# A change to a kernel

A Trainium2 kernel in raw Bass. Each change is traced through the code before it is run; then its result is given, and at the end why.

## The inputs

From the reference program:

~~~python
D_MODEL = 1024
BATCH = 1
SEQ = 1024
DEPTH = 2
DEC_BATCH = 8
DEC_SEQ = 8
PAST_LEN = 2048
PAGE_SIZE = 128
N_EVEN = (DEPTH + 1) // 2
N_ODD = DEPTH // 2
HEAD_DIM = 64
NSA_HEADS = 8
NSA_KV_HEADS = 2
NSA_GROUP = NSA_HEADS // NSA_KV_HEADS
CMP_BLOCK = 64
SEL_BLOCK = CMP_BLOCK
CMP_HIDDEN = 64
SEL_TOPK = 16
NSA_WINDOW = 512
SEL_FORCE = 1.0e4
SSM_HEADS = 8
SSM_HEAD_DIM = 64
SSM_D_INNER = SSM_HEADS * SSM_HEAD_DIM
SSM_GROUPS = 2
SSM_STATE = 128
SSM_CONV = 4
SSM_CHUNK = 128
SSM_CONV_DIM = SSM_D_INNER + 2 * SSM_GROUPS * SSM_STATE
SWA_HEADS = 16
SWA_KV_HEADS = 2
SWA_GROUP = SWA_HEADS // SWA_KV_HEADS
SWA_WINDOW = 128
FFN_HIDDEN = -(-8 * D_MODEL // (3 * 256)) * 256
Q_BLK = 128
RMS_EPS = 1e-6
NSA_WIDTH = NSA_HEADS * HEAD_DIM
NSA_KV_WIDTH = 2 * NSA_KV_HEADS * HEAD_DIM
EVEN_SPLITS = (NSA_WIDTH, NSA_KV_WIDTH, NSA_KV_WIDTH, NSA_KV_WIDTH, 3 * NSA_HEADS, SSM_D_INNER, SSM_CONV_DIM, SSM_HEADS)
EVEN_PROJ = sum(EVEN_SPLITS)
F32 = jnp.float32
~~~

The reference program's inputs, by name, type and shape:

~~~text
x_prompt: float32 [1, 1024, 1024]
x_sample: float32 [8, 8, 1024]
cache_nsa_cmp_kv: float32 [1, 160, 128, 2, 2, 64]
cache_nsa_slc_kv: float32 [1, 160, 128, 2, 2, 64]
state_nsa_win_kv: float32 [1, 8, 512, 2, 2, 64]
state_ssm: float32 [1, 8, 8, 64, 128]
state_ssm_conv: float32 [1, 8, 3, 1024]
state_swa_kv: float32 [1, 8, 128, 2, 2, 64]
page_table: int32 [8, 16]
norm_mix: float32 [2, 1024]
norm_ffn: float32 [2, 1024]
norm_final: float32 [1024]
w_in_even: float32 [1, 1024, 2848]
w_out_even: float32 [1, 1024, 1024]
cmp_pe_k: float32 [1, 64, 64]
cmp_w1_k: float32 [1, 64, 64, 64]
cmp_w2_k: float32 [1, 64, 64]
cmp_pe_v: float32 [1, 64, 64]
cmp_w1_v: float32 [1, 64, 64, 64]
cmp_w2_v: float32 [1, 64, 64]
ssm_conv_w: float32 [1, 4, 1024]
ssm_conv_b: float32 [1, 1024]
ssm_dt_bias: float32 [1, 8]
ssm_a_log: float32 [1, 8]
ssm_d: float32 [1, 8]
ssm_norm: float32 [1, 512]
w_in_odd: float32 [1, 1024, 1280]
w_out_odd: float32 [1, 1024, 1024]
swa_sinks: float32 [1, 16]
w_gate_up: float32 [2, 1024, 5632]
w_down: float32 [2, 2816, 1024]
~~~

## The kernel

This version passes the check below. Parts that the changes do not touch are left out, as marked.

~~~python
from contextlib import ExitStack
import numpy as np
import concourse.bass as bass
from concourse import mybir
F32 = mybir.dt.float32
F32R = mybir.dt.float32r
I32 = mybir.dt.int32
ALU = mybir.AluOpType
ACT = mybir.ActivationFunctionType
AX_X = mybir.AxisListType.X
P = 128
HALF = 64
D_MODEL = 1024
KC = D_MODEL // P
SEQ = 1024
NB = 8
DL = 8
TS = NB * DL
T = SEQ + TS
PT = SEQ // P
NT = PT + 1
PAST = 2048
PAGE = 128
NPAGE = PAST // PAGE
ALLPAGES = NB * NPAGE
HD = 64
G = 2
R0 = 4
R1 = 8
BLK = 64
NCB = PAST // BLK
PCB = SEQ // BLK
TOPK = 16
WIN0 = 512
WIN1 = 128
SH = 8
# ... lines 37 to 49 left out
SLOTS = 3
KVW = 3 * 256
KVG = KVW + 24
COL_KV = 512
COL_Z = COL_KV + KVG
COL_X = COL_Z + SX
COL_DT = COL_X + 1024
XPAD = CONV - 1
# ... lines 58 to 64 stand in the diff
def slopes(n):
    return 2.0 ** (-8.0 * np.arange(1, n + 1) / n)
def constants():
    f = np.float32
    c = {}
    p = np.arange(P)
# ... lines 71 to 75 left out
    dw = dist[:, SEQ - WIN0 - P:]
    c["bias_win"] = np.stack([np.where((dw >= 0) & (dw <= WIN0), -s0[g * R0] * dw, NEG) for g in range(G)], 1)
# ... lines 78 to 80 left out
    tc = np.arange(PT)[None, :, None] * P + p[:, None, None] - ((np.arange(PCB) + 1) * BLK - 1)[None, None]
# ... lines 82 to 85 left out
    b2, g, r, t = p // 64, p // 32 % 2, p // 8 % 4, p % 8
    sl = s0[g * R0 + r]
    c["dec_off"] = sl[:, None] * np.arange(BLK)[None]
    c["dec_blk"] = -sl[:, None] * (PAST + t[:, None] - BLK * np.arange(NCB)[None])
    dw = WIN0 + t[:, None] - np.arange(WIN0)[None]
    c["dec_win"] = np.where(dw <= WIN0, -sl[:, None] * dw, NEG)
    c["dec_cmp"] = -sl[:, None] * (PAST + t[:, None] - ((np.arange(NCB) + 1) * BLK - 1)[None])
    j = np.arange(TS)
    bp = np.arange(NB // 2)
    own = (j // DL)[None, None] == (2 * bp[None, :, None] + b2[:, None, None])
    dn = t[:, None, None] - (j % DL)[None, None]
    c["dec_new"] = np.where(own & (dn >= 0), -sl[:, None, None] * dn, NEG)
    q = 64 * b2 + 32 * g + t
    c["over_heads"] = (q[:, None] == q[None, :]) * 1.0
    c["earlier"] = np.broadcast_to(np.arange(NCB)[None, :] < np.arange(NCB)[:, None], (P, NCB, NCB)) * 1.0
    c["tok_rows"] = ((j[:, None, None]) == (DL * (2 * bp[None, :, None] + b2[None, None]) + t[None, None])) * 1.0
# ... lines 102 to 104 left out
    dw = WIN1 + t[:, None] - np.arange(WIN1)[None]
    c["swa_buf"] = np.where(dw <= WIN1, -sl1[:, None] * dw, NEG)
# ... lines 107 to 120 left out
INPUTS = ["x_prompt", "x_sample", "cache_nsa_cmp_kv", "cache_nsa_slc_kv", "state_nsa_win_kv", "state_ssm",
# ... lines 122 to 135 left out
        self.engine, self.sem, self.n = engine, sem, 0
# ... lines 137 to 140 left out
def build(nc, d, const):
    ctx = ExitStack()
    with ctx:
# ... lines 144 to 146 left out
        def sem(name):
            if name not in sems:
                sems[name] = ctx.enter_context(nc.semaphore(name))
            return sems[name]
        x0, h0, kv0, q0, z0, b0, w0 = 0, 8704, 17408, 24536, 28888, 33240, 42160
# ... lines 152 to 165 left out
        def at(start, *shape, parts=P):
            size = int(np.prod(shape))
            v = arena[0:parts, start:start + size]
            if len(shape) == 2:
                v = v.rearrange("p (a b) -> p a b", a=shape[0])
            if len(shape) == 3:
                v = v.rearrange("p (a b c) -> p a b c", a=shape[0], b=shape[1])
            if len(shape) == 4:
                v = v.rearrange("p (a b c e) -> p a b c e", a=shape[0], b=shape[1], c=shape[2])
            return v
# ... lines 176 to 197 left out
        peb = sb("peb", [P, 2])
# ... lines 199 to 206 left out
        table = sb("table", [1, ALLPAGES], I32)
        dtok = sb("dtok", [P, NT, 16])
        small = sb("small", [P, 64])
        ps = ctx.enter_context(nc.psum_tensor("ps", [P, 8, 512], F32))
        stage_end = sem("stage_end")
        w_split = sem("w_split")
        w_ready = [sem(f"w_ready{s}") for s in range(SLOTS)]
# ... lines 214 to 222 left out
        cmp_pages = d["cache_nsa_cmp_kv"][0].rearrange("n p a g e -> n p (a g e)")
        slc_pages = d["cache_nsa_slc_kv"][0].rearrange("n p a g e -> n p (a g e)")
# ... lines 225 to 243 left out
        PROJ0 = len(panels)
        def out_panel0(m):
            src = d["w_out_even"][0]
# ... lines 247 to 252 left out
        def out_panel1(m):
            src = d["w_out_odd"][0]
# ... lines 255 to 280 left out
        total = [0] * SLOTS
        for n, p in enumerate(panels):
            total[n % SLOTS] += 16 * len(p(wp[0]))
            w_count.append(total[n % SLOTS])
        class Engine:
            def __init__(self, e, ns, chain):
                self.e, self.ns, self.stage, self.panel, self.seen = e, ns, 0, 0, [0, 0]
                self.chain = Chain(e, sem(f"chain_{chain}"))
                self.count = {}
            def end_stage(self, name):
                assert STAGES[self.stage] == name, name
                self.stage += 1
                self.ns.drain().then_inc(stage_end, 1)
                self.e.wait_ge(stage_end, 4 * self.stage)
# ... lines 295 to 298 left out
            def next_panel(self):
                n = self.panel
                self.panel += 1
                self.e.wait_ge(w_ready[n % SLOTS], w_count[n])
                return wp[n % SLOTS]
            def free_panel(self, semaphore, value):
                panel_done.append((semaphore, value))
# ... lines 306 to 311 left out
            def unit_wait(self, s):
                self.seen[s] += 1
                self.e.wait_ge(unit_ready[s], self.seen[s])
        def f32(x):
            return x.bitcast(F32)
# ... lines 317 to 327 stand in the diff
        hv = [at(h0 + i * T, 1, T, parts=SH)[:, 0] for i in range(6)]
        conv_in = at(h0 + 6 * T, 1, 1024, parts=NB * XPAD)[:, 0]
        conv_out = at(h0 + 7 * T, 1, 1024, parts=(NB + 1) * XPAD)[:, 0]
        rows84 = at(x0, 1, P, parts=84)[:, 0]
        sinkx = at(x0 + P, 1, P, parts=1)[:, 0]
        cst = sqr[:].rearrange("p a b -> p (a b)")
        causal, causal8 = cst[:, 0:128], cst[0:TS, 128:192]
        own_seq, last_tok = cst[0:TS, 192:200], cst[0:TS, 200:264]
        m_seg = at(b0, SH, P)
        m_eac = at(b0 + 1024, SH, P)
        m_cb = at(b0 + 2048, G, P)
        m_xdt = at(b0 + 2304, SH, HD)
        m_xw = at(b0 + 2816, SH, HD)
# ... lines 341 to 344 left out
        m_bd = [at(b0 + g * 1024, NB, SN, parts=TS) for g in range(G)]
        conv_pack = cst[:, 264:264 + XC * 27].rearrange("p (c k) -> p c k", c=XC)
        free_b = b0 + R0 * T
        loads = {
            "setup_in": [(ident[:], const["ident"]),
                         (rows84[0:16], d["norm_mix"].rearrange("l (c p) -> (l c) p", p=P)),
                         (rows84[16:32], d["norm_ffn"].rearrange("l (c p) -> (l c) p", p=P)),
                         (rows84[32:40], d["norm_final"].rearrange("(c p) -> c p", p=P)),
                         (rows84[40:44], d["ssm_norm"][0].rearrange("(c p) -> c p", p=P)),
                         (rows84[44:76], d["ssm_conv_w"][0].rearrange("k (c p) -> (k c) p", p=P)),
                         (rows84[76:84], d["ssm_conv_b"][0].rearrange("(c p) -> c p", p=P)),
# ... lines 356 to 360 left out
            "table_in": [(table[:], d["page_table"].rearrange("b n -> (b n)").rearrange("(a n) -> a n", a=1))],
        }
        block = ctx.enter_context(nc.Block())
        def load(e, name, after=None):
            if after:
                e.wait_ge(stage_end, END[after])
            for dst, src in loads[name]:
                e.dma_start(dst, src).then_inc(sem(name), 16)
        def loaded(e, name):
            e.wait_ge(sem(name), 16 * len(loads[name]))
        def setup_pe(pe, E):
            loaded(pe, "setup_in")
            pe.wait_ge(sem("ones_set"), 1)
            nc.tensor.transpose(ps[:, 0, 0:84], rows84, ident[0:84, 0:84])
# ... lines 375 to 377 left out
            nc.tensor.matmul(ps[:, 1, 0:1], sinkx, ones[0:1, 0:1], start=True, stop=True)\
                .then_inc(sem("setup_mm"), 1)
        def setup_dve(dve, E):
            nc.vector.memset(ones[:], 1.0).then_inc(sem("ones_set"), 1)
            nc.vector.memset(eps_c[:], EPS)
            loaded(dve, "setup_in")
            nc.vector.tensor_copy(sinkx.rearrange("p (h t) -> p h t", t=DL),
# ... lines 385 to 388 left out
            for h2 in range(2):
                half = slice(h2 * HD, (h2 + 1) * HD)
                nc.vector.tensor_copy(d_col[half, :], ps[half, 0, 144 + h2:152:2])
            nc.vector.tensor_copy(sink_col[:], ps[:, 1, 0:1])
        def setup_act(act, E):
# ... lines 394 to 437 stand in the diff
                        half = slice(b * HD, (b + 1) * HD)
                        rhs = hid[half, kv].rearrange("p (n g) -> p n g", g=G)[:, :, g]
                        mm = nc.tensor.matmul(ps[g * HD:(g + 1) * HD, 4 + 2 * kv + b, 0:ALLPAGES], w2[half, kv], rhs,
                                              start=True, stop=True)
            mm.then_inc(sem("blocks_mm"), 1)
            pe.wait_ge(sem("blocks_out"), 1)
            for b in range(NB):
                mm = nc.tensor.transpose(ps[0:NCB, b // 4, (b % 4) * P:(b % 4 + 1) * P], vcT[:, b * NCB:(b + 1) * NCB],
# ... lines 446 to 459 stand in the diff
                nc.vector.tensor_copy(kcT[:].rearrange("p (n b) -> p n b", b=2)[:, :, b], ps[:, 4 + b, 0:ALLPAGES])
                mm = nc.vector.tensor_copy(vcT.rearrange("p (n b) -> p n b", b=2)[:, :, b], ps[:, 6 + b, 0:ALLPAGES])
            mm.then_inc(sem("blocks_out"), 1)
            dve.wait_ge(sem("blocks_mm"), 2)
            for h in range(2):
                nc.vector.tensor_copy(vc[:, 4 * h:4 * h + 4, :], ps[0:NCB, h].rearrange("p (b c) -> p b c", b=4))
        def tile_n(i):
            return P if i < PT else TS
        def load_sp(sp):
            sp.wait_ge(stage_end, END["cache"])
            for i in range(NT):
                if i >= 2:
                    sp.wait_ge(sem("x_used"), i - 1)
                src = d["x_prompt"][0, i * P:(i + 1) * P] if i < PT else d["x_sample"].rearrange("b t n -> (b t) n")
                sp.dma_start(xin[i % 2][0:tile_n(i)], src).then_inc(sem(f"x_in{i % 2}"), 16)
# ... lines 475 to 492 left out
        def load_act(act, E):
            for i in range(NT):
                n = tile_n(i)
                act.wait_ge(sem("x_used"), i + 1)
                nc.scalar.copy(xT[:, 4:8, i * P:i * P + n],
# ... lines 498 to 500 left out
        def norm_pe(pe, E, N):
            for c in range(0, N["n"], 2):
                pe.wait_ge(sem("norm_pair"), E.after("norm_pair") + 1)
                for s, (a, b) in enumerate(SPLIT):
# ... lines 505 to 508 left out
        def norm_act(act, E, N):
            for c in range(N["n"]):
                nc.scalar.activation(N["sq"](c), N["src"](c), ACT.Square).then_inc(sem("norm_sq"), 1)
            act.wait_ge(sem("norm_mm"), E.after("norm_mm") + 1)
            for s, (a, b) in enumerate(SPLIT):
                i = nc.scalar.activation(rs_flat[:, a:b], ps[:, s, 0:b - a], ACT.Ln, scale=1.0 / N["width"], bias=eps_c[:])
            E.chain(i)
            nc.scalar.activation(rs_flat, rs_flat, ACT.Exp, scale=-0.5).then_inc(sem("norm_rstd"), 1)
            if N["split"]:
                for c in range(N["n"]):
                    act.wait_ge(sem("norm_raw"), E.after("norm_raw") + 1)
                    nc.scalar.copy(h_hi[c][:], h_raw[:, c]).then_inc(sem("norm_hi"), 1)
# ... lines 521 to 584 left out
        def proj0_out(E, which, scaled, copy):
            for u, (kind, c) in enumerate(EVEN):
# ... lines 587 to 589 left out
                E.unit_wait(which)
                for j, (a, b) in enumerate(SPLIT):
                    src = ps[0:SH if kind == "dt" else P, 3 * which + j, 0:b - a]
# ... lines 593 to 604 left out
                i.then_inc(unit_free[which], 1)
# ... lines 606 to 670 left out
        def store(e, dst, src):
            stores[0] += 1
            e.dma_start(dst, src).then_inc(stored, 16)
# ... lines 674 to 697 left out
        def conv_act(act, E):
            act.wait_ge(sem("conv_stored"), 32)
            for c in range(XC):
                for out, taps in conv_taps(c):
                    i = nc.scalar.activation(out, taps[0], ACT.Identity, scale=cols[:, CONV_W + c:CONV_W + c + 1],
                                             bias=cols[:, CONV_B + c:CONV_B + c + 1])
# ... lines 704 to 864 left out
        def ssm_act(act, E):
# ... lines 866 to 879 left out
            for b in range(NB):
# ... lines 881 to 883 left out
                nc.scalar.copy(s0t, ps[:, 5 + 2 * (b % 2)]).then_inc(sem("s0t_ready"), 1)
# ... lines 885 to 904 left out
        def cmp_sp(sp):
            load(sp, "cmp_bias_in", "ssm")
            sp.wait_ge(sem("w1c_zero"), 1)
            for kv, w in enumerate(("cmp_w1_k", "cmp_w1_v")):
                if kv:
                    sp.wait_ge(sem("w1c_used"), 1)
                for b in range(2):
                    sp.dma_start(w1c[b * BLK:(b + 1) * BLK, :, b * HD:(b + 1) * HD], d[w][0]).then_inc(sem("w1c_in"), 16)
        def cmp_pool(pool, E):
            nc.gpsimd.memset(w1c, 0.0).then_inc(sem("w1c_zero"), 1)
        def cmp_pe(pe, E):
            for kv in range(2):
                pe.wait_ge(sem("w1c_in"), 32 * (kv + 1))
# ... lines 918 to 924 left out
            for kv in range(2):
                for b in range(2):
                    for g in range(G):
                        half = slice(b * HD, (b + 1) * HD)
# ... lines 929 to 933 left out
            for i in range(PT):
                for r in range(R0):
                    for g in range(G):
                        o = (i * R0 + r) * PCB
                        half = slice(g * HD, (g + 1) * HD)
                        mm = nc.tensor.matmul(ps[:, 4 + g, o:o + PCB], qT[half, r, toks(i)], kcp[half],
# ... lines 940 to 945 left out
        def cmp_act(act, E):
            for kv in range(2):
                act.wait_ge(sem("w1c_used"), kv + 1)
                nc.scalar.activation(hid_p[:, kv], ps[:, kv, 0:PT * G], ACT.Gelu_apprx_tanh, bias=peb[:, kv:kv + 1])\
# ... lines 950 to 952 left out
        def cmp_dve(dve, E):
            v, ch = nc.vector, E.chain
# ... lines 955 to 960 left out
            loaded(dve, "cmp_bias_in")
# ... lines 962 to 982 left out
            for k in range(2):
                v.tensor_copy(pcT[:, 4 * k:4 * k + 4], ps[:, 6 + k].rearrange("p (i t) -> p i t", i=4))
        kS, kW = at(h0, 1, T)[:, 0], at(h0 + T, 1, T)[:, 0]
        bias_s = at(h0 + 2 * T, G, SEQ)
        bias_w = at(h0 + 2 * T + 2048, G, WIN0 + P)
# ... lines 988 to 994 stand in the diff
        def key_tiles(u):
            _, i, _, br = UNITS[u]
            n = i + 1 if br == 0 else min(i + 1, WIN0 // P + 1)
            return i + 1 - n, n
        groups, first_group = [], []
# ... lines 1000 to 1004 left out
        def attn_pe(pe, E):
            for k, (dst0, col) in enumerate(((0, 256), (3, 512))):
# ... lines 1007 to 1014 left out
            for step in range(n_units + 5):
                if step < n_units:
# ... lines 1017 to 1021 left out
                    half = slice(g * HD, (g + 1) * HD)
                    keys = (kS, kW)[br]
                    for a in range(0, n * P, 512):
                        b = min(a + 512, n * P)
                        mm = nc.tensor.matmul(ps[:, 2 * (u % 2) + a // 512, 0:b - a], qT[half, r, toks(i)],
                                              keys[half, j0 * P + a:j0 * P + b], start=True, stop=True)
# ... lines 1028 to 1061 left out
        def copy_groups(e, copy, u, which):
            for k in range(first_group[u], first_group[u + 1]):
                _, j, n = groups[k]
                if k % 2 == which:
# ... lines 1066 to 1068 left out
                    copy(pt2[u % 2][:, j:j + n], ps[:, 4 + k % 2, 0:n * P].rearrange("p (j t) -> p j t", j=n))\
                        .then_inc(sem(f"at_copied{which}"), 1)
        def attn_dve(dve, E):
# ... lines 1072 to 1076 left out
            def finish(ri):
# ... lines 1078 to 1084 left out
                o, bank = ob[ri % 2], ps[:, 6 + ri % 2]
# ... lines 1086 to 1088 left out
                for br in range(2):
                    for g in range(G):
                        k = g * 2 + br
                        ins = v.scalar_tensor_tensor(out=o[:, g], in0=bank[:, k * HD:(k + 1) * HD],
# ... lines 1093 to 1097 left out
            for step in range(n_units + 5):
                if step < n_units:
# ... lines 1100 to 1105 left out
                    bias = (bias_s, bias_w)[br]
# ... lines 1107 to 1111 left out
                    v.tensor_tensor_reduce(sp3[u % 3][:, 0:n],
                                           ps[:, 2 * (u % 2):2 * (u % 2) + 2].rearrange("p b c -> p (b c)")[:, 0:n],
                                           bias[:, g, bias.shape[2] - n:], -1.0, -NEG, ALU.add, ALU.min,
# ... lines 1115 to 1119 left out
            v.tensor_copy(knew[:, 0], kS[:, SEQ:])
            ch(v.tensor_copy(knew[:, 1], kW[:, SEQ:]))
            ch(v.memset(qbd[:], 0.0))
            for g in range(G):
                half = slice(g * HD, (g + 1) * HD)
                v.tensor_copy(qbd[half, :, g * 32:(g + 1) * 32].rearrange("p b (r t) -> p b r t", r=R0),
                              qT[half, :, SEQ:].rearrange("p r (b t) -> p b r t", b=NB))
        def attn_act(act, E):
            act.wait_ge(sem("kt_tr"), 2)
            nc.scalar.copy(kW, ps[:, 3:6].rearrange("p b c -> p (b c)")[:, 0:T]).then_inc(sem("kt_w"), 1)
            n_units = len(UNITS)
            def out(ri):
                r, i = UNITS[4 * ri][:2]
                act.wait_ge(sem("at_ot"), ri + 1)
                nc.scalar.copy(oN[:, r, toks(i)], ps[:, 6 + ri % 2, 384:512]).then_inc(sem("at_oT"), 1)
            for step in range(n_units + 5):
                if step < n_units:
# ... lines 1137 to 1141 left out
                        act.wait_ge(sem("at_o"), u // 4 - 1)
                    nc.scalar.activation(sp3[u % 3][:, 0:n], sp3[u % 3][:, 0:n], ACT.Exp, scale=-1.0,
                                         bias=negm[:, u % 4:u % 4 + 1], accum_out=den8[:, s:s + 1])\
                        .then_inc(sem("at_exp"), 1)
                if 2 <= step < n_units + 2:
                    copy_groups(act, nc.scalar.copy, step - 2, 1)
# ... lines 1148 to 1167 stand in the diff
                           (pick, const["gate_pick"]), (dec_win, const["dec_win"]),
                           (earlier, const["earlier"].rearrange("p a b -> p (a b)"))]
        NEW_S = kvt[0:TS, PT, 256:512]
        NEW_W = kvt[0:TS, PT, 512:768]
        dgroups = []
        for bp in range(NB // 2):
            for b in (2 * bp, 2 * bp + 1):
                dgroups += [("k", bp, b, j) for j in range(4)] + [("kw", bp, b, 0)]
# ... lines 1176 to 1192 stand in the diff
                part = slice(b % 2 * HD, (b % 2 + 1) * HD)
                nc.tensor.matmul(ps[part, 0, b // 2 * NCB:(b // 2 + 1) * NCB], qbd[:, b], kcT[:, b * NCB:(b + 1) * NCB],
                                 start=True, stop=True)
            for bp in range(NB // 2):
                mm = nc.tensor.matmul(ps[:, 1, bp * 24:(bp + 1) * 24], tok_rows[:, bp], gates[0:TS, PT],
                                      start=True, stop=True)
            mm.then_inc(sem("dt_c"), 1)
            pe.wait_ge(sem("dt_pc"), 1)
            nc.tensor.matmul(ps[:, 2, 0:P], over, pc.rearrange("p b n -> p (b n)"), start=True, stop=True)\
# ... lines 1202 to 1204 left out
                if k >= 2:
                    pe.wait_ge(sem(f"dt_cp{k % 2}"), k // 2)
                return ps[:, 6 + k % 2]
            def copied(k):
                for j in (k - 1, k):
                    pe.wait_ge(sem(f"dt_cp{j % 2}"), j // 2 + 1)
# ... lines 1211 to 1222 stand in the diff
                    if b2 == 0:
                        pe.wait_ge(sem("dt_sel"), 1)
                        if bp:
                            pe.wait_ge(sem("dt_out"), bp)
                    part = slice(b2 * HD, (b2 + 1) * HD)
# ... lines 1228 to 1231 left out
                    nc.tensor.matmul(ps[part, 5, 0:TS], qbd[:, b], knew[:, 0], start=True, stop=True)
                    nc.tensor.matmul(ps[part, 5, TS:2 * TS], qbd[:, b], knew[:, 1], start=True, stop=True)\
                        .then_inc(sem("dt_qk"), 1)
                pe.wait_ge(sem("dt_p"), bp + 1)
                for j in range(6):
                    bank = group(k)
                    k += 1
                    if j < 5:
                        for i in range(4):
                            src = ds[:, 8 * j + 2 * i:8 * j + 2 * i + 2].rearrange("p a b -> p (a b)") if j < 4 \
                                else dw[:, i * P:(i + 1) * P]
                            mm = nc.tensor.transpose(bank[:, i * P:(i + 1) * P], src, ident[:])
                    else:
                        nc.tensor.transpose(bank[0:TS, 0:P], ds[:, NCB], ident[:])
                        nc.tensor.transpose(bank[0:TS, P:2 * P], dw[:, WIN0:], ident[:])
                        mm = nc.tensor.transpose(bank[0:NCB, 2 * P:3 * P], pc[:, bp], ident[:])
                    mm.then_inc(sem("dt_tr"), 1)
                copied(k - 1)
                for b2 in range(2):
                    b = 2 * bp + b2
                    c = slice(b2 * HD, (b2 + 1) * HD)
# ... lines 1253 to 1259 stand in the diff
                    mm = nc.tensor.matmul(out, NEW_W[:, P:], ptx[:, 1, c], start=False, stop=True)
                mm.then_inc(sem("dt_pv"), 1)
        def dec_copies(e, copy, which, kinds, bp, b=None):
            for k, (kind, gp, gb, j) in enumerate(dgroups):
                if k % 2 != which or kind not in kinds or gp != bp or (b is not None and gb != b):
# ... lines 1265 to 1268 left out
                if kind[0] == "p" and bp:
                    e.wait_ge(sem("dt_pv"), bp)
                bank = ps[:, 6 + k % 2]
                b4 = bank.rearrange("p (a b) -> p a b", a=4)
                if kind == "k":
                    i = copy(kts[:, 4 * j:4 * j + 4], b4)
                elif kind == "kw":
                    i = copy(ktw, b4)
                elif kind == "p":
                    i = copy(pts[:, 4 * j:4 * j + 4], b4)
                elif kind == "pw":
                    i = copy(ptw, b4)
                else:
                    copy(ptx[:, 0:2], b4[0:TS, 0:2])
                    i = copy(ptx[0:NCB, 2], bank[0:NCB, 2 * P:3 * P])
                i.then_inc(sem(f"dt_cp{which}"), 1)
        def dec_act(act, E):
            act.wait_ge(sem("dt_cs"), 1)
            nc.scalar.activation(pc, pc, ACT.Exp).then_inc(sem("dt_ce"), 1)
            for bp in range(NB // 2):
                dec_copies(act, nc.scalar.copy, 1, ("k", "kw"), bp)
                act.wait_ge(sem("dt_ms"), bp + 1)
                nc.scalar.activation(ds, ds, ACT.Exp, scale=-1.0, bias=small[:, 0:1], accum_out=small[:, 2:3])
                act.wait_ge(sem("dt_mw"), bp + 1)
                nc.scalar.activation(dw, dw, ACT.Exp, bias=small[:, 1:2], accum_out=small[:, 3:4])\
                    .then_inc(sem("dt_e"), 1)
                dec_copies(act, nc.scalar.copy, 1, ("p", "pw", "px"), bp)
        def dec_dve(dve, E):
            v, ch = nc.vector, E.chain
            loaded(dve, "dec_in")
# ... lines 1299 to 1303 left out
            ch(v.tensor_reduce(grow, gp.rearrange("p b (h k) -> p b k h", k=3), AX_X, ALU.add))
            ch(v.tensor_tensor(pc, ps[:, 0, 0:P].rearrange("p (b n) -> p b n", b=4),
                               dec_cmp.unsqueeze(1).to_broadcast([P, 4, NCB]), ALU.add))
            ch(v.tensor_reduce(m4, pc, AX_X, ALU.max))
            v.tensor_tensor(pc, pc, m4.unsqueeze(2).to_broadcast([P, 4, NCB]), ALU.subtract).then_inc(sem("dt_cs"), 1)
            dve.wait_ge(sem("dt_ce"), 1)
            ch(v.tensor_reduce(d4, pc, AX_X, ALU.add))
            ch(v.reciprocal(d4, d4))
            v.tensor_tensor(pc, pc, d4.unsqueeze(2).to_broadcast([P, 4, NCB]), ALU.mult).then_inc(sem("dt_pc"), 1)
            dve.wait_ge(sem("dt_c"), 2)
            ch(v.tensor_copy(imp, ps[:, 2, 0:P].rearrange("p (b n) -> p b n", b=4)))
            for bp in range(NB // 2):
                other = imp[:, bp].unsqueeze(1).to_broadcast([P, NCB, NCB])
# ... lines 1317 to 1329 left out
            for bp in range(NB // 2):
# ... lines 1331 to 1345 left out
                v.tensor_scalar(dw, dw, small[:, 5:6], None, ALU.mult).then_inc(sem("dt_p"), 1)
                dec_copies(dve, v.tensor_copy, 0, ("p", "pw", "px"), bp)
                dve.wait_ge(sem("dt_pv"), bp + 1)
                for b2 in range(2):
                    for g in range(G):
                        half = slice(g * HD, (g + 1) * HD)
# ... lines 1352 to 1372 left out
        def split_unit(pe, E, s, chunks, w_of, rhs_of, first_of_stage=False):
# ... lines 1374 to 1388 left out
        def pool_split(pool, E, count):
            for _ in range(count):
# ... lines 1391 to 1393 left out
                nc.gpsimd.tensor_tensor(w_lo[n % SLOTS][:], w, f32(w_hi[n % SLOTS][:]), ALU.subtract).then_inc(w_split, 1)
# ... lines 1395 to 1416 left out
        def ffn_act(act, E):
            for f, e in FGROUPS:
                for k in range(f, e):
# ... lines 1420 to 1425 left out
                    nc.scalar.copy(a_hi[k - f][:], a_raw[:, k - f]).then_inc(sem("hidden_hi"), 1)
# ... lines 1427 to 1450 left out
        def proj1_out(E, ns, which, scaled, copy):
            token_major_out(E, ns, copy, which, [256], kvt1)
            for r in range(R1):
# ... lines 1454 to 1456 left out
                E.unit_wait(which)
                for j, (a, b) in enumerate(SPLIT):
                    i = scaled(qT1[:, r, a:b], ps[:, 3 * which + j, 0:b - a], HD ** -0.5)
                i.then_inc(unit_free[which], 1)
# ... lines 1461 to 1469 left out
        def swa_pe(pe, E):
# ... lines 1471 to 1476 left out
            for step in range(n_units + 4):
                if step < n_units:
# ... lines 1479 to 1481 left out
                    for k in range(4):
                        i, g = 2 * i2 + k // 2, k % 2
                        half = slice(g * HD, (g + 1) * HD)
# ... lines 1485 to 1526 left out
        def swa_copy(e, copy, u, ii):
# ... lines 1528 to 1530 left out
            src = ps[:, 4 + ii].rearrange("p (k t) -> p k t", k=4)
            dst = pt1[u % 2][:, 4 * ii:4 * ii + 4]
            if U1[u][1] == 0 and ii == 0:
                src, dst = src[:, 1::2], dst[:, 1::2]
            copy(dst, src).then_inc(sem(f"sw_copied{ii}"), 1)
        def swa_dve(dve, E):
# ... lines 1537 to 1541 left out
            for step in range(n_units + 3):
                if step < n_units:
# ... lines 1544 to 1549 left out
                    bias = bias1[:, 2 * r:2 * r + 2]
# ... lines 1551 to 1583 left out
        def swa_act(act, E):
            n_units = len(U1)
            for step in range(n_units + 4):
                if step < n_units:
# ... lines 1588 to 1593 left out
                    for k in range(4):
                        i = nc.scalar.activation(s1[u % 2][:, k], s1[u % 2][:, k], ACT.Exp,
                                                 bias=neg1[u % 2][:, k:k + 1], accum_out=dn[:, k:k + 1])
# ... lines 1597 to 1643 left out
        def swa_dec_dve(dve, E):
            v, ch = nc.vector, E.chain
            ch(v.memset(qbd1, 0.0))
            for g in range(G):
                half = slice(g * HD, (g + 1) * HD)
# ... lines 1649 to 1677 left out
            for k in range(2):
                for g in range(G):
                    half = slice(g * HD, (g + 1) * HD)
                    src = ps[half, 2 + k].rearrange("p (b g r t) -> p b g r t", b=4, g=G, r=R1)[:, :, g]
# ... lines 1682 to 1700 left out
        def store_copy(e, copy, which):
            for i in range(NT):
# ... lines 1703 to 1706 left out
                copy(yo[i % 2][0:n, which * 512:(which + 1) * 512], ps[0:n, 2 * (i % 2) + which])\
                    .then_inc(sem(f"y_half{which}"), 1)
# ... lines 1709 to 1722 left out
        def norm(n, src, dst, g0, width, sq=None, split=False):
# ... lines 1724 to 1763 left out
        def _(dve):
            E = Engine(dve, nc.vector, "dve")
            body = {"setup": setup_dve, "cache": cache_dve, "load": load_dve, "proj0": proj0_dve, "prep": prep_dve,
                    "conv": conv_dve, "ssm": ssm_dve, "cmp": cmp_dve, "attn": attn_dve, "dec": dec_dve,
# ... lines 1768 to 1779 left out
        def _(pool):
            E = Engine(pool, nc.gpsimd, "pool")
            body = {"cache": cache_pool, "prep": prep_pool, "ssm": ssm_pool, "cmp": cmp_pool, "swa": swa_pool}
            for name in STAGES:
                if name in ("ffn0", "ffn1"):
                    E.panel = len(panels) - N_FFN if name == "ffn1" else PROJ0 + 4
                    pool_split(pool, E, SLOTS)
                    norm_pool(pool, E, NORMS[name])
                    pool_split(pool, E, N_FFN - SLOTS)
# ... lines 1789 to 1795 left out
        def _(sp):
            sent = [0]
            def weights(upto):
                while sent[0] < upto:
                    n = sent[0]
                    if n >= SLOTS:
                        sp.wait_ge(*panel_done[n - SLOTS])
                    for dst, src in panels[n](wp[n % SLOTS]):
                        sp.dma_start(dst, src).then_inc(w_ready[n % SLOTS], 16)
                    sent[0] += 1
            load(sp, "setup_in")
            load(sp, "table_in")
            loaded(sp, "table_in")
            cache_sp(sp)
            weights(SLOTS)
# ... lines 1811 to 1822 stand in the diff
            weights(n + 5 + SLOTS)
            load(sp, "dec1_in", "proj1")
            load(sp, "new1_in", "swa")
            weights(len(panels))
            store_sp(sp)
# ... lines 1828 to 1849 left out
~~~

## The check

Each version is built for the chip and then run in the instruction-level simulator with its race detector on. The run must end, and the outputs must be finite and agree with the reference within bounds. A version can fail by a data race, a semaphore race, a deadlock, NaN or inf, wrong values, a read of memory that it has not written, or a refusal by the build. The simulator fills memory that was never written with NaN and refuses most reads of bytes that still belong to an earlier tile.

## Change 1, to the kernel above

~~~diff
--- before.py
+++ after.py
@@ -58,7 +58,7 @@
 XS0 = XPAD + SEQ
 XW = XS0 + NB * (XPAD + DL)
 ARENA = 48304
-PG = 32
+LD = 8
 STAGES = ["setup", "cache", "load", "proj0", "prep", "conv", "ssm", "cmp", "attn", "dec", "out0", "ffn0",
           "proj1", "swa", "swa_dec", "out1", "ffn1", "store"]
 END = {name: 4 * (n + 1) for n, name in enumerate(STAGES)}
@@ -317,11 +317,12 @@
         def gain(kind, l=0):
             return {"mix": KC * l, "ffn": 2 * KC + KC * l, "final": 4 * KC, "ssm": 5 * KC}[kind]
         CONV_W, CONV_B = 44, 76
-        PGC = PG + 1
-        xg = [at(h0 + s * PGC * 256, PGC, 256) for s in range(2)]
-        w1b = [at(h0 + 2 * PGC * 256 + s * BLK * P, BLK, P) for s in range(2)]
-        hid = at(x0, 2, NPAGE * NB * G)
-        vcT = at(x0 + 512, 1, NB * NCB)[:, 0]
+        CP = ALLPAGES + 1
+        EH = BLK // 2
+        xg = at(0, CP, 256)
+        w1b = [at(CP * 256 + s * EH * P, EH, P) for s in range(2)]
+        hid = at(CP * 256 + 2 * EH * P, 2, ALLPAGES * G)
+        vcT = at(CP * 256 + 2 * EH * P + 2 * ALLPAGES * G, 1, NB * NCB)[:, 0]
         xin = [at(kv0 + s * D_MODEL, D_MODEL, 1)[:, :, 0] for s in range(2)]
         dtraw = rstd[0:SH].rearrange("p a b -> p (a b)")[:, 0:T]
         acum = dtraw
@@ -394,44 +395,43 @@
             loaded(act, "setup_in")
             E.chain(nc.scalar.activation(head_c[:, 2:3], head_c[:, 1:2], ACT.Exp))
             nc.scalar.mul(head_c[:, 2:3], head_c[:, 2:3], -1.0)
-        NG = ALLPAGES // PG
-        NCOL = PGC * G
+        def page_loads(e, pool_view, slot, first, semaphore):
+            pages = [e.value_load(table[0:1, first + i:first + i + 1], min_val=0, max_val=159) for i in range(LD)]
+            for i, page in enumerate(pages):
+                e.dma_start(slot(i), pool_view[bass.ds(page, 1)].rearrange("a p n -> p (a n)")).then_inc(semaphore, 16)
+        def cache_pages(e, which):
+            for first in range(which * LD, ALLPAGES, 2 * LD):
+                page_loads(e, cmp_pages, lambda i: xg[:, first + i], first, sem(f"pages_in{which}"))
         def cache_sp(sp):
-            for kv, (w, pe_) in enumerate((("cmp_w1_k", "cmp_pe_k"), ("cmp_w1_v", "cmp_pe_v"))):
+            sp.wait_ge(sem("w1_zero"), 2)
+            for kv, pe_ in enumerate(("cmp_pe_k", "cmp_pe_v")):
                 for b in range(2):
-                    half = slice(b * BLK, (b + 1) * BLK)
-                    sp.wait_ge(sem("w1_zero"), 2)
-                    sp.dma_start(w1b[kv][half, :, b * HD:(b + 1) * HD], d[w][0]).then_inc(sem("w1_in"), 16)
-                    for s in range(2):
-                        for g in range(G):
-                            c = kv * P + g * HD
-                            sp.dma_start(xg[s][half, PG, c:c + HD], d[pe_][0]).then_inc(sem("pe_in"), 16)
-            for n in range(NG):
-                if n >= 2:
-                    sp.wait_ge(sem("hid_mm"), 2 * (n - 1))
-                for j in range(0, PG, 8):
-                    pages = [sp.value_load(table[0:1, n * PG + j + i:n * PG + j + i + 1], min_val=0, max_val=159)
-                             for i in range(8)]
-                    for i, page in enumerate(pages):
-                        sp.dma_start(xg[n % 2][:, j + i, :], cmp_pages[bass.ds(page, 1)].rearrange("a p n -> p (a n)"))\
-                            .then_inc(sem(f"pages_in{n % 2}"), 16)
+                    for g in range(G):
+                        sp.dma_start(xg[b * BLK:(b + 1) * BLK, ALLPAGES, kv * P + g * HD:kv * P + (g + 1) * HD], d[pe_][0])\
+                            .then_inc(sem("pe_in"), 16)
+            cache_pages(sp, 0)
+            for q in range(4):
+                if q >= 2:
+                    sp.wait_ge(sem("w1_used"), q - 1)
+                w = d[("cmp_w1_k", "cmp_w1_v")[q // 2]][0][:, (q % 2) * EH:(q % 2 + 1) * EH]
+                for b in range(2):
+                    sp.dma_start(w1b[q % 2][b * BLK:(b + 1) * BLK, :, b * HD:(b + 1) * HD], w)\
+                        .then_inc(sem(f"w1_in{q % 2}"), 16)
         def cache_pool(pool, E):
-            for kv in range(2):
-                nc.gpsimd.memset(w1b[kv][:], 0.0).then_inc(sem("w1_zero"), 1)
+            for w in w1b:
+                nc.gpsimd.memset(w, 0.0).then_inc(sem("w1_zero"), 1)
         def cache_pe(pe, E):
-            pe.wait_ge(sem("w1_in"), 64)
-            pe.wait_ge(sem("pe_in"), 16 * 16)
-            for n in range(NG):
-                pe.wait_ge(sem(f"pages_in{n % 2}"), 16 * PG * (n // 2 + 1))
-                if n >= 2:
-                    pe.wait_ge(sem("hid_out"), 2 * (n - 1))
-                for kv in range(2):
-                    for e in range(HD):
-                        mm = nc.tensor.matmul(ps[:, 2 * (n % 2) + kv, 0:NCOL], w1b[kv][:, e, :],
-                                              xg[n % 2][:, :, kv * P + e:(kv + 1) * P:HD],
-                                              start=e == 0, stop=e == HD - 1)
-                    mm.then_inc(sem("hid_mm"), 1)
-            pe.wait_ge(sem("hid_out"), 2 * NG)
+            pe.wait_ge(sem("pe_in"), 16 * 8)
+            for which in range(2):
+                pe.wait_ge(sem(f"pages_in{which}"), 16 * ALLPAGES // 2)
+            for q in range(4):
+                pe.wait_ge(sem(f"w1_in{q % 2}"), 32 * (q // 2 + 1))
+                for e in range(EH):
+                    c = q // 2 * P + q % 2 * EH + e
+                    mm = nc.tensor.matmul(ps[:, q // 2, 0:CP * G], w1b[q % 2][:, e, :], xg[:, :, c:c // P * P + P:HD],
+                                          start=q % 2 == 0 and e == 0, stop=q % 2 == 1 and e == EH - 1)
+                mm.then_inc(sem("w1_used"), 1)
+            pe.wait_ge(sem("hid_out"), 2)
             for kv in range(2):
                 for b in range(2):
                     for g in range(G):
@@ -446,14 +446,12 @@
                                          ident[:])
             mm.then_inc(sem("blocks_mm"), 1)
         def cache_act(act, E):
-            for n in range(NG):
-                for kv in range(2):
-                    bank = ps[:, 2 * (n % 2) + kv]
-                    act.wait_ge(sem("hid_mm"), 2 * n + kv + 1)
-                    if n == 0:
-                        E.chain(nc.scalar.copy(peb[:, kv:kv + 1], bank[:, PG * G:PG * G + 1]))
-                    nc.scalar.activation(hid[:, kv, n * PG * G:(n + 1) * PG * G], bank[:, 0:PG * G],
-                                         ACT.Gelu_apprx_tanh, bias=peb[:, kv:kv + 1]).then_inc(sem("hid_out"), 1)
+            cache_pages(act, 1)
+            for kv in range(2):
+                act.wait_ge(sem("w1_used"), 2 * kv + 2)
+                E.chain(nc.scalar.copy(peb[:, kv:kv + 1], ps[:, kv, ALLPAGES * G:ALLPAGES * G + 1]))
+                nc.scalar.activation(hid[:, kv], ps[:, kv, 0:ALLPAGES * G], ACT.Gelu_apprx_tanh, bias=peb[:, kv:kv + 1])\
+                    .then_inc(sem("hid_out"), 1)
         def cache_dve(dve, E):
             dve.wait_ge(sem("blocks_mm"), 1)
             for b in range(2):
@@ -988,7 +986,8 @@
         sp3 = [at(h0 + 2 * T + 3328 + k * 1024, 1, 1024)[:, 0] for k in range(3)]
         pt2 = [at(free_b + 1536 + k * 1024, 8, P) for k in range(2)]
         ob = [at(free_b + 3584 + k * P, G, HD) for k in range(2)]
-        knew = at(free_b + 3840, 2, TS)
+        after_s = free_b + 6208 + NPAGE * 256
+        knew = at(after_s + 144, 2, TS)
         negm, den8, scal = small[:, 0:4], small[:, 8:16], small[:, 16:24]
         loads["bias_in"] = [(bias_s, const["bias_slc"]), (bias_w, const["bias_win"])]
         UNITS = [(r, i, g, br) for r in range(R0) for i in range(PT) for g in range(G) for br in range(2)]
@@ -1148,20 +1147,21 @@
                 if step >= 9 and step % 4 == 1:
                     out(step // 4 - 2)
             out(n_units // 4 - 1)
-        rs = [at(h0 + s * 4096, NPAGE, 256) for s in range(2)]
+        rs_places = [at(h0, NPAGE, 256), at(h0 + 4096, NPAGE, 256), at(free_b + 2112, NPAGE, 256), at(free_b + 6208, NPAGE, 256)]
+        rs = [rs_places[(b + 3) % 4] for b in range(NB)]
+        ptx, pc = at(h0 + 8192, 3, P, parts=TS), at(h0 + 8576, NB // 2, NCB)
         kts, ktw = at(kv0, NPAGE, P), at(kv0 + 2048, 4, P)
         rw = [at(kv0 + 2560 + s * 1024, 4, 256) for s in range(2)]
         dec_cmp, dec_blk = at(kv0 + 4608, 1, NCB)[:, 0], at(kv0 + 4640, 1, NCB)[:, 0]
         dec_off, dec_new = at(kv0 + 4672, 1, BLK)[:, 0], at(kv0 + 4736, NB // 2, TS)
         over, tok_rows = at(kv0 + 4992, 1, P)[:, 0], at(kv0 + 5120, NB // 2, P, parts=TS)
         pick, dec_win = at(kv0 + 5632, 1, 24)[:, 0], at(kv0 + 5656, 1, WIN0)[:, 0]
-        pts, ptw, ptx = at(q0, NPAGE, P), at(q0 + 2048, 4, P), at(q0 + 2560, 3, P, parts=TS)
-        earlier = at(q0 + 2944, 1, NCB * NCB)[:, 0]
-        imp, selb = at(q0 + 3968, NB // 2, NCB), at(q0 + 4096, NB // 2, NCB + 1)
-        grow = at(q0 + 4228, NB // 2, 3)
+        pts, ptw = at(q0, NPAGE, P), at(q0 + 2048, 4, P)
+        dw = at(q0 + 2560, 1, WIN0 + TS)[:, 0]
+        earlier = at(q0 + 3136, 1, NCB * NCB)[:, 0]
+        imp, selb = at(q0 + 4160, NB // 2, NCB), at(after_s, NB // 2, NCB + 1)
+        grow = at(after_s + 132, NB // 2, 3)
         ds = at(free_b, NCB + 1, BLK)
-        dw = at(free_b + 2112, 1, WIN0 + TS)[:, 0]
-        pc = at(free_b + 2688, NB // 2, NCB)
         ra, rb = at(free_b, NCB, NCB), at(free_b + 1024, NCB, NCB)
         loads["dec_in"] = [(dec_cmp, const["dec_cmp"]), (dec_blk, const["dec_blk"]), (dec_off, const["dec_off"]),
                            (dec_new, const["dec_new"]), (over, const["over_heads"]), (tok_rows, const["tok_rows"]),
@@ -1176,17 +1176,20 @@
             dgroups += [("p", bp, 0, j) for j in range(4)] + [("pw", bp, 0, 0), ("px", bp, 0, 0)]
         def dec_sp(sp):
             load(sp, "dec_in", "attn")
-            for b in range(NB):
-                if b >= 2:
-                    sp.wait_ge(sem("dt_pv"), b // 2)
-                sp.dma_start(rw[b % 2], d["state_nsa_win_kv"][0, b].rearrange("(j p) a g e -> p j (a g e)", p=P))\
-                    .then_inc(sem(f"raw_in{b % 2}"), 16)
-                for j in range(0, NPAGE, 8):
-                    o = b * NPAGE + j
-                    pages = [sp.value_load(table[0:1, o + i:o + i + 1], min_val=0, max_val=159) for i in range(8)]
-                    for i, page in enumerate(pages):
-                        sp.dma_start(rs[b % 2][:, j + i, :], slc_pages[bass.ds(page, 1)].rearrange("a p n -> p (a n)"))\
-                            .then_inc(sem(f"raw_in{b % 2}"), 16)
+            for bp in range(NB // 2):
+                if bp >= 2:
+                    sp.wait_ge(sem("dt_pv"), bp - 1)
+                for b in (2 * bp, 2 * bp + 1):
+                    if b:
+                        dec_pages(sp, b)
+                if bp:
+                    sp.wait_ge(sem("dt_pv"), bp)
+                for b in (2 * bp, 2 * bp + 1):
+                    sp.dma_start(rw[b % 2], d["state_nsa_win_kv"][0, b].rearrange("(j p) a g e -> p j (a g e)", p=P))\
+                        .then_inc(sem(f"win_in{b % 2}"), 16)
+        def dec_pages(sp, b):
+            for j in range(0, NPAGE, LD):
+                page_loads(sp, slc_pages, lambda i: rs[b][:, j + i, :], b * NPAGE + j, sem(f"seq_in{b % 4}"))
         def dec_pe(pe, E):
             loaded(pe, "dec_in")
             for b in range(NB):
@@ -1211,12 +1214,13 @@
             for bp in range(NB // 2):
                 for b2 in range(2):
                     b = 2 * bp + b2
-                    pe.wait_ge(sem(f"raw_in{b2}"), 16 * (NPAGE + 1) * (bp + 1))
+                    pe.wait_ge(sem(f"seq_in{b % 4}"), 16 * NPAGE * (b // 4 + 1))
+                    pe.wait_ge(sem(f"win_in{b2}"), 16 * (bp + 1))
                     for j in range(5):
                         bank = group(k)
                         k += 1
                         for i in range(4):
-                            src = rs[b2][:, 4 * j + i, 0:P] if j < 4 else rw[b2][:, i, 0:P]
+                            src = rs[b][:, 4 * j + i, 0:P] if j < 4 else rw[b2][:, i, 0:P]
                             mm = nc.tensor.transpose(bank[:, i * P:(i + 1) * P], src, ident[:])
                         mm.then_inc(sem("dt_tr"), 1)
                     copied(k - 1)
@@ -1253,7 +1257,7 @@
                     out = ps[:, 5, P + b2 * HD:P + (b2 + 1) * HD]
                     nc.tensor.matmul(out, vc[:, b], ptx[0:NCB, 2, c], start=True, stop=False)
                     for j in range(NPAGE):
-                        nc.tensor.matmul(out, rs[b2][:, j, P:], pts[:, j, c], start=False, stop=False)
+                        nc.tensor.matmul(out, rs[b][:, j, P:], pts[:, j, c], start=False, stop=False)
                     nc.tensor.matmul(out, NEW_S[:, P:], ptx[:, 0, c], start=False, stop=False)
                     for j in range(4):
                         nc.tensor.matmul(out, rw[b2][:, j, P:], ptw[:, j, c], start=False, stop=False)
@@ -1811,12 +1815,14 @@
             load_sp(sp)
             weights(PROJ0)
             load(sp, "prep_in", "proj0")
-            weights(PROJ0 + SLOTS)
             load(sp, "ssm_in", "prep")
             load(sp, "ssm_state_in", "conv")
             cmp_sp(sp)
             load(sp, "bias_in", "cmp")
+            sp.wait_ge(stage_end, END["proj0"])
+            dec_pages(sp, 0)
             dec_sp(sp)
+            sp.wait_ge(stage_end, END["dec"])
             n = PROJ0 + 4 + N_FFN
             weights(n + 5)
             load(sp, "bias1_in", "ffn0")
~~~

### Trace

1. Hunks in order.
- `PG` becomes `LD = 8`.
- Cache layout: one `xg` of 129 pages at 0, half-width `w1b`, `hid` and `vcT` behind them.
- Cache stage: `page_loads`, pages split over SP and ACT (`pages_in0/1`), `w1_in0/1`, `w1_used`, banks 0 and 1.
- `cache_act`: issues page loads, waits on `w1_used`.
- `knew` moves to `after_s + 144`.
- Four `rs_places`; `ptx`, `pc`, `dw`, `earlier`, `imp`, `selb`, `grow` move.
- `dec_sp`: `seq_in0..3`, `win_in0/1`.
- `dec_pe`: new waits, `rs[b]` in transposes and PV matmuls.
- SP program: `weights(PROJ0 + SLOTS)` removed, `dec_pages(sp, 0)` and two `stage_end` waits added.

2. Cache layout, in floats. `xg` 0..33024 (129×256). `w1b` 33024..37120 and 37120..41216. `hid` 41216..41728. `vcT` 41728..41984. All lie under `w0 = 42160`, so `weights(SLOTS)`, issued after `cache_sp`, does not touch them.

3. Does `xg` at 0 collide with setup data? `rows84` is at x0..128 and `sinkx` at 128..256, which is `xg[:, 0]`. Page 0 is loaded by SP: `cache_pages(sp, 0)`, `first = 0`. Setup PE reads `rows84` and `sinkx`, and DVE writes `sinkx`. SP runs outside `Engine` and has no stage wait before `cache_sp`, but `cache_sp` opens with `sp.wait_ge(sem("w1_zero"), 2)`. `w1_zero` is raised by `cache_pool`, Pool's body for "cache". `END` counts 4 per stage, so Pool passes `end_stage("setup")` and its `wait_ge(stage_end, 4)` first, which follows the drains of all four engines. The order holds through that chain. The loop line calling `end_stage` is left out.

4. Does ACT read `table` before it lands? ACT now runs `cache_pages(act, 1)` and `e.value_load(table[0:1, 8:9], ...)` as its first cache instruction. `table` is written by SP: `load(sp, "table_in")`, a DMA raising `sem("table_in")` by 16. The printed wait on it is `loaded(sp, "table_in")`, on SP alone. `cache_pages` and `page_loads` hold no wait. `setup_act` is printed in full: `loaded(act, "setup_in")`, an Exp, a mul. So ACT enters the cache stage ordered after `setup_in` and `stage_end >= 4`.

5. Can those waits cover the table DMA? `stage_end` is raised by four `Engine` drains; the printed `setup_pe`, `setup_dve` and `setup_act` wait on `setup_in`, `ones_set` and the like, never on `table_in`. SP raises no semaphore after `loaded(sp, "table_in")` that ACT waits on before its `value_load`. The table DMA is issued after the `setup_in` DMAs, so completion of those says nothing about it. The Trainium skill, "DMA: Bandwidth & Descriptors", states that only the full increment of a DMA's own semaphore means its data has landed, and that completion is not in issue order. The DMA write of `table` and ACT's read of `table[0, 8..15]` are unordered. In time the small DMA most likely lands during setup, but no semaphore edge exists. This is a data race.

6. Cache PE. `pe_in`: 2×2×2 = 8 DMAs, wait 128. Each `pages_in`: `range(0,128,16)` gives 8 groups of 8, 64 DMAs, 1024 = `16 * ALLPAGES // 2`. The lambdas are used inside the same trip, so `first` is current. Columns: q=0,e=0 gives `0:128:64`; q=1,e=31 gives c=63, `63:128:64`; q=3,e=31 gives c=191, `191:256:64`. Each has 2 columns × 129 = 258 = `CP * G`, within a bank. `start` falls on q=0 and q=2, in banks 0 and 1 separately. Page 128 is fully written by the `pe_in` DMAs.

7. `w1b` reuse. q=2 waits `w1_used >= 1`, q=3 waits `>= 2`, each attached to the last matmul reading that slot; `w1_in` waits are 32, 32, 64, 64. The off-diagonal zeros stay. ACT reads bank 0 after `w1_used >= 2` while PE writes bank 1, and bank 1 after 4. `hid_out >= 2` precedes the `hid` reads. These counts close.

8. Decode layout. `free_b = 33240 + 4×1088 = 37592`. `rs_places[2]` 39704..43800, `rs_places[3]` 43800..47896 = `after_s`. `selb` to 48028, `grow` to 48040, `knew` 48040..48168, under 48304. These reach into the weight region 42160..48304. The removed `weights(PROJ0 + SLOTS)` and the new `wait_ge(stage_end, END["dec"])` keep the out0 panels away until decode ends. The proj0 panels are spent by `END["proj0"]`. Whether other stages, such as `w1c`, use that region is in lines left out.

9. Early load. `rs[0] = rs_places[3]` is loaded after `load(sp, "bias_in", "cmp")`, which has waited for `END["cmp"]`. Attention's `pt2` and `ob` end at `free_b + 3840 = 41432`, below 43800. `knew` starts past 47896. `rs[3]` overlaps `pt2`/`ob`, but follows `load(sp, "dec_in", "attn")`.

10. Other moves. `ptx` h0+8192..8576 and `pc` to h0+8704 = kv0. `dw` q0+2560..3136 (576 floats), `earlier` to 4160, `imp` to 4288, under z0−q0 = 4352. `dw` is now inside `qT`'s likely area, written only in the decode stage, after `qbd` is built in attention. `ds` ends at `free_b + 2112`, where `rs_places[2]` starts.

11. `dec_sp` by hand. bp=0: b=1, then `rw` 0,1. bp=1: b=2,3 into fresh places, `dt_pv >= 1`, then `rw`. bp=2: `dt_pv >= 1`, b=4,5 reuse the places of b=0,1, last read by bp=0's PV. bp=3: `dt_pv >= 2`, b=6,7 reuse those of b=2,3. `seq_in` waits are 256 for b<4 and 512 for b≥4; the second batch issues only after PE has passed the first wait, by way of `dt_pv`. `win_in` goes 16, 32, 48, 64 with one DMA in flight. No cycle: bp's PV needs only loads gated by `dt_pv >= bp`.

12. Weights afterwards. `weights(n + 5)` now sends panel PROJ0 onward after decode; its `panel_done` waits refer to proj0 panels already freed, so no deadlock. `value_load` and dynamic DMA on ACT are new; ACT is an HWDGE issuer, and on register-indexed loads from it the Trainium skill does not say.

13. Weighing. The layout, counts and reuse in steps 2, 3 and 6 to 12 close on printed lines. The one open fault is step 5: ACT's `value_load` of `table` has no `loaded(act, "table_in")` before it, and it lies at the start of the cache stage, ahead of everything else changed. The missing order holds on every schedule, though the values read are probably right, so the outcome depends on the detector tracking a sequencer load from SBUF. The forecast is a data race on `table`.

Verdict before the run: it fails with a data race (chance of passing: 27 in 100).

### Result

The version failed with a data race.

~~~text
RaceCondition: Single-core race (core 0)
READ(table) without proper synchronization with prior op WRITE(table) that updates table_in to 16, but this READ only waited on table_in >= 0. The prior op is SDMA packets on HWDGE queue of SP (qSPDynamicHW) engines 0 (#15 on engine 0).
Prior Instruction I-23006 :  SP DMACopy out=[dt.int32@table_set:[[128, 1], [1, 128]]] in=[dt.int32@in_page_table_set:[[128, 1], [1, 128]]] queue=qSPDynamicHW mode=Copy oob_is_err=True cce_op=AluOpType.bypass single_packet=False ant_dge_precooked=True  update:S[table_in]+=16
Current Instruction I-16196 : ACT TensorLoad wait:S[stage_end]>=4 out=[R[Activation_tmp_load_table_16195]] in=[dt.int32@table_set+8:[[128, 1], [1, 1]]] 
~~~

## Trying a fix

Step 5 found this fault: the ACT TensorLoad of `table_set+8` waits on `stage_end>=4` and on `table_in` only at 0, while SP's DMACopy raises it to 16. A repair can give ACT its own wait for 16 before its first `value_load`.

~~~diff
--- before.py
+++ after.py
@@ -447,4 +447,5 @@
             mm.then_inc(sem("blocks_mm"), 1)
         def cache_act(act, E):
+            loaded(act, "table_in")
             cache_pages(act, 1)
             for kv in range(2):
~~~

`loaded(act, "table_in")` waits for the full 16 of the single table DMA and precedes all 64 loads of the page numbers on ACT. SP keeps its own wait, and no other printed engine reads `table`. The wait cannot deadlock, since SP issues that DMA before any wait on ACT. The remaining risk is a second fault in the new arena layout, where left-out lines may still use the early page slot or the moved decode tiles. Chance of passing: 80 in 100.

The patched version passed the check.

The run confirms that `loaded(act, "table_in")` closes the race on `table` and that no other fault shows in the simulator; the patched version was not run on a chip. The patch cures the fault: it orders the table DMA before ACT's reads. It gives up no part of the change and holds ACT back only until data that it needs has landed. The new arena layout, which the forecast held open, passed with it, and the printed code shows no other reader of `table` left without a wait.

## Why change 1 failed

The rule comes from the Trainium skill, "DMA: Bandwidth & Descriptors": data has landed only once the DMA's own semaphore has its full increment, and DMAs issued from one engine need not complete in issue order. Before the change SP was the only engine that read `table` in the printed code, and `loaded(sp, "table_in")` ahead of `cache_sp(sp)` protected those reads.

A chip is exposed too: if the DMA lands late, ACT takes stale words as page numbers and fetches wrong pages. How often that would happen was not measured.

The trace in hindsight. Steps 4 and 5 decided it, and they hold. Two statements are false as written, and neither bears on the verdict. Step 12 says that the `panel_done` waits of `weights(n + 5)` refer to proj0 panels already freed. Only the first `SLOTS` = 3 waits do: panel n waits on `panel_done[n - SLOTS]`, so the later waits are on panels from `PROJ0` onward, which are freed only as the later stages run. The patched version shows no deadlock there. Step 13 says that steps 2, 3 and 6 to 12 close on printed lines, but steps 3 and 8 lean on lines left out.

The result settles step 13's doubt: the detector tracks a sequencer load from SBUF. The patched version shows that step 12's register-indexed loads on ACT build and run in the simulator; on a chip, not run.

Step 3 rested on the left-out `end_stage` call, step 5 on partly printed `setup_pe` and `setup_dve`, and step 8 on left-out uses of the space above `w0`. Step 5's "most likely lands during setup" and step 10's "likely area" for `qT` were guesses. No second fault was named, and the run of the patched version showed none.

To carry over. When a change moves or splits work onto another engine, list every DMA-loaded buffer that the work reads, `value_load` sources included, and check that the new engine is ordered after that DMA's completion, as in the patch by a wait on that DMA's own semaphore, or by a chain that passes through it.
